# A change to a kernel

A Trainium2 kernel in raw Bass. Each change is traced through the code before it is run; then its result is given, and at the end why.

## The inputs

From the reference program:

~~~python
D_MODEL = 1024
BATCH = 1
SEQ = 128
DEPTH = 2
DEC_BATCH = 1
DEC_SEQ = 512
PAST_LEN = 128
GRID_W = 64
Q_BLOCK = 128
ROPE_BASE = 10000.0
NORM_EPS = 1e-6
HA = 4
DA = 64
HB = 4
NOPE = 64
ROPE_B = 32
VB = 128
Q_LORA = 192
KV_LORA = 128
HC = 8
NC = 64
W_LORA = 64
A_LORA = 64
G_LORA = 128
WKV_LN_EPS = 64e-5
WKV_DECAY_SCALE = 0.606531
HD = 8
PD = 64
G_SSM = 2
NS = 64
CHUNK = 128
D_INNER = HD * PD
CONV_CH = D_INNER + 2 * G_SSM * NS
F_FF = 2816
A_COLS = 3 * HA * 2 * DA
B_COLS = Q_LORA + KV_LORA + ROPE_B
C_COLS = 3 * HC * NC + 2 * W_LORA + 2 * A_LORA + G_LORA
D_COLS = D_INNER + CONV_CH + HD
MIX_WIDTH = HA * 2 * DA + HB * VB
kernel_name = 'hybrid_diffusion_trunk_step'
~~~

The reference program's inputs, by name, type and shape:

~~~text
x_prompt: float32 [1, 128, 1024]
x_sample: float32 [1, 512, 1024]
cache_l0_k: float32 [1, 4, 128, 128]
cache_l0_v: float32 [1, 4, 128, 128]
cache_l0_ckv: float32 [1, 128, 128]
cache_l0_kpe: float32 [1, 128, 32]
state_l1_wkv_fwd: float32 [1, 8, 64, 64]
state_l1_wkv_bwd: float32 [1, 8, 64, 64]
state_l1_ssm_fwd: float32 [1, 8, 64, 64]
state_l1_ssm_bwd: float32 [1, 8, 64, 64]
c: float32 [1, 1024]
c_ctx: float32 [1024]
ada_w_0: float32 [1024, 6144]
ada_b_0: float32 [6144]
norm1_0: float32 [1024]
norm2_0: float32 [1024]
ffn_up_0: float32 [1024, 5632]
ffn_conv_w_0: float32 [3, 5632]
ffn_conv_b_0: float32 [5632]
ffn_down_0: float32 [2816, 1024]
l0_w_in: float32 [1024, 1888]
l0_lambda_q1: float32 [64]
l0_lambda_k1: float32 [64]
l0_lambda_q2: float32 [64]
l0_lambda_k2: float32 [64]
l0_subln: float32 [128]
l0_q_norm: float32 [192]
l0_w_uq: float32 [192, 384]
l0_kv_norm: float32 [128]
l0_w_ukv: float32 [128, 768]
l0_w_out: float32 [1024, 1024]
ada_w_1: float32 [1024, 6144]
ada_b_1: float32 [6144]
norm1_1: float32 [1024]
norm2_1: float32 [1024]
ffn_up_1: float32 [1024, 5632]
ffn_conv_w_1: float32 [3, 5632]
ffn_conv_b_1: float32 [5632]
ffn_down_1: float32 [2816, 1024]
l1_w_in: float32 [1024, 3208]
l1_mu: float32 [1920]
l1_w0: float32 [2, 512]
l1_w2: float32 [2, 64, 512]
l1_a0: float32 [2, 512]
l1_a2: float32 [2, 64, 512]
l1_g2: float32 [128, 512]
l1_k_k: float32 [512]
l1_k_a: float32 [512]
l1_r_k: float32 [8, 64]
l1_ln_w: float32 [512]
l1_ln_b: float32 [512]
l1_conv_w: float32 [3, 768]
l1_conv_b: float32 [768]
l1_A_log: float32 [2, 8]
l1_dt_bias: float32 [2, 8]
l1_D: float32 [2, 8]
l1_gnorm: float32 [512]
l1_w_out: float32 [1024, 1024]
norm_f: float32 [1024]
~~~

## The kernel

This version passes the check below. Parts that the changes do not touch are left out, as marked.

~~~python
import math
from contextlib import ExitStack
import numpy as np
import concourse.bass as bass
from concourse import mybir
F32 = mybir.dt.float32
ALU = mybir.AluOpType
ACT = mybir.ActivationFunctionType
AXX = mybir.AxisListType.X
P = 128
D = 1024
KT = D // P
NL, NP_, NPAST = 512, 128, 128
NT = NL + NP_
NK = NT + NPAST
FF = 2816
FT = FF // P
HA, DA = 4, 64
HB, NOPE, ROPE, VB = 4, 64, 32, 128
QL, KVL = 192, 128
QK = NOPE + ROPE
HC, NC_ = 8, 64
HD, PD, NS = 8, 64, 64
# ... lines 24 to 29 stand in the diff
def param_columns():
    at, n = {}, 0
    for name, w in ([("cond", 2 * KT)] +
                    [(f"{k}{i}", w) for i in range(2) for k, w in
                     (("ada_b", 48), ("norm1", KT), ("norm2", KT), ("ffn_b", 2 * FT), ("ffn_w", 3 * 2 * FT))] +
                    [("norm_f", KT), ("lam", 4), ("subln", 1), ("q_norm", 2), ("kv_norm", 1),
# ... lines 36 to 41 left out
def const_columns():
    at, n = {}, 0
    for name, w in (("ident", P), ("blk", P), ("rotA", P), ("rotB", P), ("cosA", NL), ("sinA", NL),
                    ("cosB", NL), ("sinB", NL), ("gmask", 2 * P), ("armask", 4 * P), ("lev", 7 * 2 * P),
# ... lines 46 to 49 left out
def build(nc, t_in, t_out):
# ... lines 51 to 53 left out
    with ctx:
# ... lines 55 to 58 left out
        ps_all = ctx.enter_context(nc.psum_tensor("ps", [P, 8 * 512], F32))
        def bank(b, n=512, p0=0, p1=P):
            return ps_all[p0:p1, 512 * b:512 * b + n]
        ring = sb("ring", RING * SLOT)
        h_b = sb("h", KT * NT)
        merged_b = sb("merged", KT * NT)
        par = sb("par", NPAR)
        mods = sb("mods", 2 * 96)
        geff = sb("geff", 4 * 16)
        ones = sb("ones", P)
        ident = sb("ident", P)
        blk = sb("blk", P)
        stat = sb("stat", 2 * NT)
        sqb = sb("sqb", 2 * NT)
        small = sb("small", 160)
# ... lines 74 to 84 left out
        hn_b = take0(KT * NT)
        W0 = KT * NT
        def tile(buf, t, a=0, b=NT, n=NT):
            return buf[:, t * n + a:t * n + b]
        h = lambda t, a=0, b=NT: tile(h_b, t, a, b)
        hn = lambda t, a=0, b=NT: tile(hn_b, t, a, b)
        merged = lambda t, a=0, b=NT: tile(merged_b, t, a, b)
        def pc(name, i=0, w=1, p0=0, p1=P):
            return par[p0:p1, PC[name] + i:PC[name] + i + w]
        blocks = []
# ... lines 95 to 108 stand in the diff
                for b in range(FT // 2):
                    src = up.rearrange("(k p) c -> p k c", p=P)
                    blocks.append(("up", [(src[:, :, 256 * b:256 * b + 256], KT, 0, 256, 512),
                                          (src[:, :, FF + 256 * b:FF + 256 * b + 256], KT, 256, 256, 512)]))
                for b in range(KT):
                    blocks.append(("down", [(down[:, P * b:P * b + P].rearrange("(k p) c -> p k c", p=P), FT, 0, P, P)]))
        plan()
        full = [sem(f"block_loaded{i}") for i in range(RING)]
        parts_before = [[0] * (len(blocks) + 1) for _ in range(RING)]
        for n, (_, parts) in enumerate(blocks):
            for i in range(RING):
                parts_before[i][n + 1] = parts_before[i][n] + (len(parts) if n % RING == i else 0)
        released = []
        used = [0]
        def next_block(pe):
            n = used[0]
            used[0] += 1
            _, parts = blocks[n]
            pe.wait_ge(full[n % RING], 16 * parts_before[n % RING][n + 1])
            kt, width = parts[0][1], parts[0][4]
            return ring[:, (n % RING) * SLOT:(n % RING) * SLOT + kt * width].rearrange("p (k c) -> p k c", k=kt)
        S = {}
        def sg(name):
            if name not in S:
                S[name] = sem(name)
            return S[name]
# ... lines 135 to 148 left out
        def mm(pe, out, lhsT, rhs, first=True, last=True):
            return pe.matmul(out, lhsT, rhs, start=first, stop=last)
        def project(pe, pair, lhs, rhs, nk, p1=P, toks=SEG, p0=0):
            for k in range(nk):
                for a, b in toks:
                    ins = mm(pe, ps_all[p0:p1, 1024 * pair + a:1024 * pair + b], lhs(k), rhs(k, a, b),
                             k == 0, k == nk - 1)
# ... lines 156 to 186 stand in the diff
        def norm_act(act, n, shift, src=h, nt=KT, last=False):
            for t in range(nt):
                if t >= 2:
                    act.wait_ge(sg("norm_sum"), 8 * n + t - 1)
                if last:
                    pass
                act.activation(tile(sqb, t % 2), src(t), ACT.Square).then_inc(sg("norm_sq"), 1)
            act.wait_ge(sg("norm_sum"), 8 * n + 8)
            act.activation(stat[:, 0:NT], pair_ap(3), ACT.Sqrt, bias=small[:, 16:17], scale=1.0 / D)\
                .then_inc(sg("norm_root"), 1)
            if shift is not None:
                for t in range(nt):
                    act.wait_ge(sg("norm_scaled"), 8 * n + t + 1)
                    act.activation(hn(t, 0, NL), hn(t, 0, NL), ACT.Identity, bias=shift(t, 0)).then_inc(sg("hn_half"), 1)
                    act.activation(hn(t, NL, NT), hn(t, NL, NT), ACT.Identity, bias=shift(t, 1)).then_inc(sg("hn_ready"), 1)
        def norm_pe(pe, n):
            for t in range(KT):
                pe.wait_ge(sg("norm_sq"), 8 * n + t + 1)
                for a, b in SEG:
                    ins = mm(pe, pair_ap(3, a, b), ones[:, :], tile(sqb, t % 2, a, b), t == 0, t == KT - 1)
                ins.then_inc(sg("norm_sum"), 1)
        def norm_dve(dve, n, gain, ch, out=hn):
            dve.wait_ge(sg("norm_root"), n + 1)
            ch(dve.reciprocal(stat[:, NT:2 * NT], stat[:, 0:NT]))
            for t in range(KT):
                dve.scalar_tensor_tensor(out(t, 0, NL), h(t, 0, NL), gain(t, 0), stat[:, NT:NT + NL], ALU.mult, ALU.mult)
                dve.scalar_tensor_tensor(out(t, NL, NT), h(t, NL, NT), gain(t, 1), stat[:, NT + NL:2 * NT],
                                         ALU.mult, ALU.mult).then_inc(sg("norm_scaled"), 1)
        def g_eff(n):
            return lambda t, c: geff[:, 16 * n + 2 * t + c:16 * n + 2 * t + c + 1]
        res_no = [0]
        def residual_dve(dve, base, gate, ch):
            for m in range(KT):
                dve.wait_ge(sg("res_prod"), base + m + 1)
                dve.scalar_tensor_tensor(h(m, 0, NL), pair_ap(m % 2, 0, NL), gate(m, 0), h(m, 0, NL), ALU.mult, ALU.add)
                dve.scalar_tensor_tensor(h(m, NL, NT), pair_ap(m % 2, NL, NT), gate(m, 1), h(m, NL, NT),
                                         ALU.mult, ALU.add).then_inc(sg("res_done"), 1)
            dve.wait_ge(sg("res_done"), base + KT)
        def wout_pe(pe, base):
            for b in range(2):
                w = next_block(pe)
                for m in range(4):
# ... lines 229 to 231 left out
                    project(pe, n % 2, lambda k: w[:, k, P * m:P * m + P], merged, KT).then_inc(sg("res_prod"), 1)
                released.append((sg("res_prod"), base + 4 * b + 4))
# ... lines 234 to 237 left out
        def conv3_dve(dve, acc, psrc, w0, w2, ch, final=None):
            for i, (a, b) in enumerate(SEG):
                ch(dve.scalar_tensor_tensor(acc(a + 1, b), psrc(a, b - 1), w0, acc(a + 1, b), ALU.mult, ALU.add))
            for i, (a, b) in enumerate(SEG):
                ins = dve.scalar_tensor_tensor(acc(a, b - 1), psrc(a + 1, b), w2, acc(a, b - 1), ALU.mult, ALU.add)
# ... lines 243 to 246 left out
        def ffn_pe(pe, l):
            for b in range(FT // 2):
                w = next_block(pe)
                for i in range(2):
                    for half in range(2):
# ... lines 252 to 254 left out
                        project(pe, n % 2, lambda k: w[:, k, 256 * half + P * i:256 * half + P * i + P], hn, KT)\
                            .then_inc(sg("up_prod"), 1)
                released.append((sg("up_prod"), 2 * FT * l + 4 * b + 4))
            base = KT * (2 * l + 1)
            pe.wait_ge(sg("gated"), FT * (l + 1))
            for m in range(KT):
                w = next_block(pe)
# ... lines 262 to 264 left out
                released.append((sg("res_prod"), base + m + 1))
        def cw(l, tap, t):
            return pc(f"ffn_w{l}", tap * 2 * FT + t)
        def ffn_act(act, l):
            for m in range(FT):
                for half in range(2):
# ... lines 271 to 274 left out
                    act.activation(tile(cacc, 2 * (m % 2) + half), pair_ap(n % 2), ACT.Identity,
                                   bias=pc(f"ffn_b{l}", half * FT + m), scale=cw(l, 1, half * FT + m))\
# ... lines 277 to 280 left out
        def ffn_dve(dve, l, ch):
# ... lines 282 to 292 left out
            residual_dve(dve, KT * (2 * l + 1), lambda t, c: mod(l, 5, t, c), ch)
# ... lines 294 to 299 left out
        def stats_act(act, planned):
            i, c, items = planned
            for srcs, mat, scale, eps, outs in items:
# ... lines 303 to 310 left out
                act.activation(stat[:, (i % 2) * NT:(i % 2) * NT + NT], pair_ap(3), ACT.Sqrt,
                               bias=small[:, eps:eps + 1], scale=scale).then_inc(sg("st_root"), 1)
# ... lines 313 to 326 left out
        def stats_dve(dve, planned, ch):
            i, c, items = planned
            for srcs, mat, scale, eps, outs in items:
                dve.wait_ge(sg("st_root"), i + 1)
                st = stat[:, (i % 2) * NT:(i % 2) * NT + NT]
# ... lines 332 to 341 left out
        q_b, k_b, v_b = tk(4 * NT), tk(4 * NK), tk(6 * 512)
# ... lines 343 to 345 left out
        cosA, sinA, cosB, sinB, rotA, rotB = tk(NL), tk(NL), tk(NL), tk(NL), tk(P), tk(P)
        rt_b = tk(NL)
# ... lines 348 to 351 left out
        def rope(dve, x, x_raw, psum, cos, sin, ch, p0=0, p1=P, done=None):
            ch(dve.tensor_tensor(rt_b[p0:p1, :], psum, sin[p0:p1, :], ALU.mult))
            ch(dve.tensor_tensor(x, x, cos[p0:p1, :], ALU.mult))
            ins = dve.tensor_tensor(x, x, rt_b[p0:p1, :], ALU.add)
# ... lines 356 to 359 left out
        def mix0_pe(pe):
            n = 0
            for part in range(2):
                w = next_block(pe)
                for m in range(4):
                    if n >= 3:
                        pe.wait_ge(sg("m0_copied"), n - 2)
                    project(pe, n % 3, lambda k: w[:, k, P * m:P * m + P], hn, KT).then_inc(sg("m0_prod"), 1)
                    n += 1
                released.append((sg("m0_prod"), n))
            w = next_block(pe)
            for tt in range(5):
                pe.wait_ge(sg("m0_copied"), n - 2)
                for k in range(KT):
                    ins = mm(pe, bank(2 * (n % 3)), hn(k, P * tt, P * tt + P), w[:, k, :], k == 0, k == KT - 1)
                ins.then_inc(sg("m0_prod"), 1)
                n += 1
            released.append((sg("m0_prod"), n))
            w = next_block(pe)
            for c0, c1 in ((0, 128), (128, 192), (192, 320), (256, 352)):
                pe.wait_ge(sg("m0_copied"), n - 2)
                project(pe, n % 3, lambda k: w[:, k, c0:c1], hn, KT, p1=c1 - c0).then_inc(sg("m0_prod"), 1)
                n += 1
            released.append((sg("m0_prod"), n))
            pe.wait_ge(sg("m0_loaded"), 16 * 14)
            for m in range(8):
# ... lines 386 to 388 left out
                src = q(m, 0, NL) if m < 4 else kk_(m - 4, 0, NL)
                mm(pe, bank(m % 2), rotA[:, :], src).then_inc(sg("m0_rot"), 1)
            pe.wait_ge(sg("m0_roped"), 8)
            mm(pe, bank(0, 512, 0, QK), rotB[0:QK, 0:QK], kpe_b[0:QK, 0:NL]).then_inc(sg("m0_rot"), 1)
# ... lines 393 to 395 left out
            mm(pe, bank(0, 2), ones[0:64, :], small[0:64, 26:28]).then_inc(sg("lam_sum"), 1)
        low_norms = plan_stats([
            ([(tile(qd_b, 0), P), (qd_b[0:64, NT:2 * NT], 64)], ones, 1.0 / QL, 16,
             [(tile(qd_b, 0), tile(qd_b, 0), pc("q_norm", 0), P),
              (qd_b[0:64, NT:2 * NT], qd_b[0:64, NT:2 * NT], pc("q_norm", 1, 1, 0, 64), 64)]),
            ([(sqb[:, 0:NT] if False else merged(0), P)], ones, 1.0 / KVL, 16,
             [(merged(0), merged(0), pc("kv_norm"), P)])])
        def mix0_act(act):
            n = 0
            for m in range(8):
                act.wait_ge(sg("m0_prod"), n + 1)
                if m < 4:
                    act.activation(q(m), pair_ap(n % 3), ACT.Copy, scale=DA ** -0.5).then_inc(sg("m0_copied"), 1)
                else:
                    act.activation(kk_(m - 4, 0, NL), pair_ap(n % 3, 0, NL), ACT.Copy)
                    act.activation(kk_(m - 4, KP0, NK), pair_ap(n % 3, NL, NT), ACT.Copy).then_inc(sg("m0_copied"), 1)
                n += 1
            for tt in range(5):
                act.wait_ge(sg("m0_prod"), n + 1)
                slot = tt if tt < 4 else 5
                act.activation(v_b[:, 512 * slot:512 * slot + 512], bank(2 * (n % 3)), ACT.Copy).then_inc(sg("m0_copied"), 1)
                n += 1
            for i in range(4):
                act.wait_ge(sg("m0_prod"), n + 1)
                pp = n % 3
                if i == 0:
                    act.activation(tile(qd_b, 0), pair_ap(pp), ACT.Copy).then_inc(sg("m0_copied"), 1)
                elif i == 1:
                    act.activation(qd_b[0:64, NT:2 * NT], pair_ap(pp, 0, NT, 0, 64), ACT.Copy).then_inc(sg("m0_copied"), 1)
                elif i == 2:
                    act.activation(merged(0), pair_ap(pp), ACT.Copy).then_inc(sg("m0_copied"), 1)
                else:
                    act.activation(kpe_b[0:QK, 0:NL], pair_ap(pp, 0, NL, 0, QK), ACT.Copy)
                    act.activation(kpe_b[64:QK, KP0:NK], pair_ap(pp, NL, NT, 64, QK), ACT.Copy).then_inc(sg("m0_copied"), 1)
# ... lines 430 to 433 left out
            act.activation(small[:, 28:30], bank(0, 2), ACT.Exp).then_inc(sg("lam_exp"), 1)
        def mix0_dve(dve, ch):
            for m in range(9):
                dve.wait_ge(sg("m0_rot"), m + 1)
                if m < 8:
                    src = q(m, 0, NL) if m < 4 else kk_(m - 4, 0, NL)
                    rope(dve, src, src, bank(m % 2), cosA, sinA, ch, done=sg("m0_roped"))
                else:
                    x = kpe_b[64:QK, 0:NL]
# ... lines 443 to 445 left out
            ch(dve.tensor_copy(ckv_b[:, 0:NL], merged(0, 0, NL)))
            ch(dve.tensor_copy(ckv_b[:, KP0:NK], merged(0, NL, NT)))
            lp = par[0:64, PC["lam"]:PC["lam"] + 4].rearrange("p (a b) -> p a b", b=2)
            dve.tensor_tensor(small[0:64, 26:28], lp[:, :, 0], lp[:, :, 1], ALU.mult).then_inc(sg("lam_prod"), 1)
            lam_init = 0.8 - 0.6 * math.exp(0.0)
            dve.wait_ge(sg("lam_exp"), 1)
            ch(dve.tensor_tensor(small[:, NEGLAM:NEGLAM + 1], small[:, 29:30], small[:, 28:29], ALU.subtract))
            ch(dve.tensor_scalar(small[:, NEGLAM:NEGLAM + 1], small[:, NEGLAM:NEGLAM + 1], -lam_init, None, ALU.add))
            ch(dve.tensor_scalar(small[:, SUB8:SUB8 + 1], pc("subln"), 1.0 - lam_init, None, ALU.mult))
        def att_units():
            return [(hd, qt) for hd in range(4) for qt in range(5)]
        def att_pe(pe, g):
            maps = 2 - g
            units = att_units()
            x = f"att{g}_"
            def scores(u):
                hd, qt = units[u]
# ... lines 463 to 471 left out
                        ins = mm(pe, pair_ap(i % 2, 512, 640), lhs, key(512, 640))
                    else:
                        ins = mm(pe, pair_ap(i % 2, 0, P), lhs, key(KP0, NK))
                    ins.then_inc(sg(x + "scores"), 1)
            def transposes(u):
                hd, qt = units[u]
# ... lines 478 to 483 stand in the diff
                                       ident[:, :])
                ins.then_inc(sg(x + "turned"), 1)
            def values(hd):
                pe.wait_ge(sg(x + "turned_out"), 5 * hd + 5)
                if hd >= 1:
                    pe.wait_ge(sg(x + "out"), hd)
# ... lines 490 to 502 stand in the diff
            maps = 2 - g
            units = att_units()
            x = f"att{g}_"
            for u in range(len(units) + 2):
                if u < len(units):
                    hd, qt = units[u]
                    w = NT if qt < 4 else P
                    for s in range(maps):
# ... lines 511 to 516 left out
                        act.activation(pb, pair_ap(i % 2, 0, w), ACT.Exp, bias=small[:, c:c + 1],
                                       accum_out=small[:, c + 4:c + 5]).then_inc(sg(x + "exp"), 1)
                if 1 <= u <= len(units):
                    hd, qt = units[u - 1]
# ... lines 521 to 524 left out
                    if qt < 4:
                        dst = dT_b[:, o:o + 2560].rearrange("p (k q) -> p k q", k=5)
                        act.activation(dst[:, 0:4, P * qt:P * qt + P], bank(4).rearrange("p (k q) -> p k q", k=4), ACT.Copy)
                        act.activation(dst[:, 4, P * qt:P * qt + P], bank(5, P), ACT.Copy).then_inc(sg(x + "turned_out"), 1)
                    else:
                        act.activation(dTp_b[:, (hd % 2) * P:(hd % 2) * P + P], bank(4, P), ACT.Copy)\
                            .then_inc(sg(x + "turned_out"), 1)
                if u >= 2 and units[u - 2][1] == 4:
# ... lines 533 to 544 stand in the diff
                        i = maps * u + s
                        dve.wait_ge(sg(x + "scores"), i + 1)
# ... lines 547 to 552 stand in the diff
                    dve.wait_ge(sg(x + "exp"), maps * v + maps)
                    pb = pr_b[:, (v % 2) * 2 * NT:(v % 2) * 2 * NT + w]
                    c = 36 + (maps * v) % 4
                    ch(dve.reciprocal(small[:, c + 4:c + 4 + maps], small[:, c:c + maps]))
                    if g == 0:
                        pb2 = pr_b[:, (v % 2) * 2 * NT + NT:(v % 2) * 2 * NT + NT + w]
                        ch(dve.tensor_tensor(small[:, c + 5:c + 6], small[:, c + 5:c + 6], small[:, NEGLAM:NEGLAM + 1], ALU.mult))
                        ch(dve.tensor_scalar(pb, pb, small[:, c + 4:c + 5], None, ALU.mult))
                        dve.scalar_tensor_tensor(pb, pb2, small[:, c + 5:c + 6], pb, ALU.mult, ALU.add)\
                            .then_inc(sg(x + "probs"), 1)
                    else:
                        dve.tensor_scalar(pb, pb, small[:, c + 4:c + 5], None, ALU.mult).then_inc(sg(x + "probs"), 1)
        subln_norms = plan_stats([
            ([(merged(t), P)], ones, 1.0 / P, 16, [(merged(t), merged(t), small[:, SUB8:SUB8 + 1], P)]) for t in range(4)])
        def up0_pe(pe):
# ... lines 568 to 584 left out
            for hd in range(4):
# ... lines 586 to 588 left out
                mm(pe, bank(4 + hd % 2, 512, 0, QK), rotB[0:QK, 0:QK], q_b[0:QK, NT * hd:NT * hd + NL]).then_inc(sg("u0_rot"), 1)
        def up0_act(act):
            for hd in range(4):
                act.wait_ge(sg("u0_prod"), hd + 1)
                act.activation(q_b[0:QK, NT * hd:NT * hd + NT], pair_ap(hd % 2, 0, NT, 0, QK), ACT.Copy,
                               scale=QK ** -0.5).then_inc(sg("u0_copied"), 1)
            for hd in range(4):
                act.wait_ge(sg("u0_prod"), hd + 5)
                act.activation(k_b[0:64, NK * hd:NK * hd + NK], pair_ap(hd % 2, 0, NK, 0, 64), ACT.Copy)\
                    .then_inc(sg("u0_copied"), 1)
            for tt in range(6):
                act.wait_ge(sg("u0_prod"), tt + 9)
                act.activation(v_b[:, 512 * tt:512 * tt + 512], bank(2 * (tt % 2)), ACT.Copy).then_inc(sg("u0_copied"), 1)
# ... lines 602 to 604 left out
        def up0_dve(dve, ch):
            for hd in range(4):
                dve.wait_ge(sg("u0_rot"), hd + 1)
                x = q_b[64:QK, NT * hd:NT * hd + NL]
# ... lines 609 to 622 left out
        def mix1_pe(pe):
            n = 0
            for cols in (4, 4, 2, 4, 4, 4, 3):
                w = next_block(pe)
                for m in range(cols):
                    if n >= 3:
                        pe.wait_ge(sg("p1_done"), n - 2)
                    project(pe, n % 3, lambda k: w[:, k, P * m:P * m + P], hn, KT).then_inc(sg("p1_prod"), 1)
                    n += 1
                if cols == 2:
                    pe.wait_ge(sg("p1_done"), n - 2)
                    for i in range(4):
                        ins = project(pe, n % 3, lambda k: w[:, k, 256:264], hn, KT, p1=32 * i + 8, p0=32 * i)
                    ins.then_inc(sg("p1_prod"), 1)
                    n += 1
                released.append((sg("p1_prod"), n))
# ... lines 639 to 648 left out
        def p1_taps(n):
            _, _, i = p1_dst(n)
            if n < 10:
                return pc("conv_w", i), pc("conv_w", 6 + i), pc("conv_w", 12 + i), pc("conv_b", i)
            return (small[:, MUH + i:MUH + i + 1], small[:, MU1 + i:MU1 + i + 1], small[:, MUH + i:MUH + i + 1], 0.0)
        CONV_N = [n for n in range(4, 26) if n != 10]
        def mix1_act(act):
            act.activation(small[0:40, EXPA:EXPA + 1], pc("A_log", 0, 1, 0, 40), ACT.Exp).then_inc(sg("exp_A"), 1)
# ... lines 657 to 670 left out
        def mix1_dve(dve, ch):
            ch(dve.tensor_scalar(small[:, MUH:MUH + 15], pc("mu", 0, 15), 0.5, None, ALU.mult))
            ch(dve.tensor_scalar(small[:, KA1:KA1 + 4], pc("k_a", 0, 4), -1.0, 1.0, ALU.mult, ALU.add))
            ch(dve.tensor_tensor(small[:, DSUM:DSUM + 4], pc("Dskip", 0, 4), pc("Dskip", 4, 4), ALU.add))
            dve.tensor_scalar(small[:, MU1:MU1 + 15], pc("mu", 0, 15), -1.0, 1.0, ALU.mult, ALU.add).then_inc(sg("mu_ready"), 1)
            ch(dve.memset(dq_b[:, :], 0.0))
            c = 0
            for n in range(26):
# ... lines 679 to 681 left out
                elif n == 10:
                    dve.wait_ge(sg("p1_prod"), n + 1)
                    for i in range(4):
                        ins = dve.tensor_scalar(dq_b[32 * i:32 * i + 8, :], pair_ap(n % 3, 0, NT, 32 * i, 32 * i + 8),
                                                pc("dt_bias", 0, 1, 32 * i, 32 * i + 8), None, ALU.add)
# ... lines 687 to 708 left out
        def ssd_prep_dve(dve, ch):
# ... lines 710 to 713 left out
            ch(dve.tensor_tensor(dq_b[0:104, :], dq_b[0:104, :], spa[0:104, :], ALU.add))
            dve.wait_ge(sg("exp_A"), 1)
            ch(dve.tensor_scalar(dA[0:40, :], dq_b[0:40, :], small[0:40, EXPA:EXPA + 1], -1.0, ALU.mult, ALU.mult))
            ch(dve.tensor_tensor_scan(cumA[0:40, :], c_reset[0:40, :], dA[0:40, :], 0.0, ALU.mult, ALU.add))
# ... lines 718 to 720 left out
            dve.tensor_tensor(c3(dq_b, 32, 40), c3(dq_b, 32, 40), c3(cumA, 32, 40)[:, :, P - 1:P].to_broadcast([8, 5, P]),
                              ALU.add).then_inc(sg("dq_ready"), 1)
            for t in range(4):
                ch(dve.tensor_scalar(merged(4 + t), tile(xs_b, t), small[:, DSUM + t:DSUM + t + 1], None, ALU.mult))
# ... lines 725 to 901 left out
        def wkv_prep_act(act, j):
            stats_act(act, kk_norms[j])
            for d in range(2):
# ... lines 905 to 909 left out
                act.activation(ag_b[:, :], pair_ap(1), ACT.Sigmoid, bias=pc("a0", 4 * d + j)).then_inc(sg("wkv_sig"), 1)
                if d == 0:
                    act.wait_ge(sg("wkv_vt"), j + 1)
                    act.activation(vt_b[:, :], ps_all[:, 2048:2048 + NT], ACT.Copy).then_inc(sg("wkv_vtcp"), 1)
# ... lines 914 to 923 left out
        def wkv_prep_dve(dve, j, ch):
            dve.tensor_scalar(kk_b[:, :], k_(j), pc("k_k", j), None, ALU.mult).then_inc(sg("wkv_kx"), 1)
# ... lines 926 to 1017 left out
        def wkv_solve_act(act, j, g, between):
            grp = GROUPS[g]
            for a, s in enumerate(grp):
                act.wait_ge(sg("wkv_bkt"), step("act", "bkt"))
                k = kslot(j, g, a)
                act.activation(bkt_b[:, 512 * k:512 * k + 512], bank(0), ACT.Copy).then_inc(sg("wkv_bkcp"), 1)
            for a, s in enumerate(grp):
                act.wait_ge(sg("wkv_tv"), step("act", "tv"))
                act.activation(ts(a, 0, 512), bank(4 + 2 * a), ACT.Copy).then_inc(sg("wkv_t0"), 1)
# ... lines 1027 to 1029 left out
        def wkv_solve_dve(dve, j, g, ch, between):
# ... lines 1031 to 1033 left out
            for a, s in enumerate(grp):
# ... lines 1035 to 1047 left out
                dve.tensor_tensor(i4(kept(k, XFo)), i4(vs(a, 0, 512)), ident[:, :].unsqueeze(1).to_broadcast([P, 4, P]),
                                  ALU.add).then_inc(sg("wkv_x0"), 1)
            dve.wait_ge(sg("wkv_t0"), wkv_quads(j, g) + len(grp))
            for lev in range(1, 7):
                for a, s in enumerate(grp):
                    dve.wait_ge(sg("wkv_lt"), step("dve", "lt"))
                    dve.tensor_tensor(e2(vs(a, 0, 512)), e2(bank(a)),
                                      c_lev[:, 256 * lev:256 * lev + 256].unsqueeze(1).to_broadcast([P, 2, 256]), ALU.mult)\
# ... lines 1056 to 1058 left out
                for a, s in enumerate(grp):
                    if lev < 6:
                        dve.wait_ge(sg("wkv_tfull"), step("dve", "tv"))
                        dve.tensor_tensor(ts(a, 0, 512), ts(a, 0, 512), bank(4 + 2 * a), ALU.add).then_inc(sg("wkv_tcp"), 1)
                    dve.wait_ge(sg("wkv_vx"), step("dve", "vx"))
                    x = kept(kslot(j, g, a), XFo)
                    dve.tensor_tensor(x, x, bank(5 + 2 * a), ALU.add).then_inc(sg("wkv_xf" if lev == 6 else "wkv_xcp"), 1)
# ... lines 1066 to 1105 left out
        def wkv_apply_act(act, j, g):
            def pieces(a, s):
                def u0():
                    act.wait_ge(sg("wkv_u0"), step("act", "u0"))
                    act.activation(u0_b[:, :].rearrange("p (e x) -> p e x", e=2),
                                   ps_all[:, 1024:2048].rearrange("p (e x) -> p e x", e=2)[:, :, 0:P], ACT.Copy)\
                        .then_inc(sg("wkv_u0cp"), 1)
                def u():
                    act.wait_ge(sg("wkv_u"), step("act", "u"))
                    act.activation(u_b[:, :], bank(2, 256), ACT.Copy).then_inc(sg("wkv_ucp"), 1)
                return [u0, u, lambda: None]
            return [x for a, s in enumerate(GROUPS[g]) for x in pieces(a, s)]
        def wkv_apply_dve(dve, j, g, ch):
            def pieces(a, s):
# ... lines 1120 to 1131 left out
                def y():
                    dve.wait_ge(sg("wkv_y"), step("dve", "y"))
                    for e in range(2):
                        for d in range(2):
                            c = chunk_of(s, d)
                            yy = merged(j, P * c, P * c + P)[64 * e:64 * e + 64]
                            ch(dve.tensor_tensor(yy, yy, bank(2 + e)[64 * e:64 * e + 64, P * d:P * d + P], ALU.add))
                        sc = ssc_b[64 * e:64 * e + 64, :]
                        ch(dve.tensor_tensor(sc, sc, bank(2 + e)[64 * e:64 * e + 64, 256:384], ALU.add))
# ... lines 1141 to 1150 left out
        y_norms = plan_stats([([(merged(j), P)], blk, 1.0 / 64, 18, [(merged(j), merged(j), pc("ln_w", j), P)])
                              for j in range(4)])
        def post_pe(pe):
            for j in range(4):
                if j >= 1:
                    pe.wait_ge(sg("y_centred"), j)
                for a, b in SEG:
                    ins = mm(pe, pair_ap(0, a, b), blk[:, :], merged(j, a, b))
# ... lines 1159 to 1169 left out
        def post_dve(dve, ch):
            for j in range(4):
                dve.wait_ge(sg("y_mean"), j + 1)
                dve.scalar_tensor_tensor(merged(j), pair_ap(0), -1.0 / 64, merged(j), ALU.mult, ALU.add)\
# ... lines 1174 to 1176 left out
            for j in range(4):
                ch(dve.tensor_scalar(merged(j), merged(j), pc("ln_b", j), None, ALU.add))
                dve.scalar_tensor_tensor(kk_b[:, :], r_(j), pc("r_k", j), k_(j), ALU.mult, ALU.mult)\
                    .then_inc(sg("rk_ready"), 1)
                dve.wait_ge(sg("bonus"), j + 1)
                ch(dve.tensor_tensor(kk_b[:, :], pair_ap(0), v_(j), ALU.mult))
                ch(dve.tensor_tensor(merged(j), merged(j), kk_b[:, :], ALU.add))
                dve.tensor_tensor(merged(j), merged(j), pair_ap(1), ALU.mult).then_inc(sg("y_gated"), 1)
            dve.wait_ge(sg("y_gated"), 4)
        block = ctx.enter_context(nc.Block())
# ... lines 1187 to 1193 stand in the diff
            leave_phase(pe, PE_)
            att_pe(pe, 0)
            stats_pe(pe, subln_norms)
            leave_phase(pe, PE_)
            up0_pe(pe)
            leave_phase(pe, PE_)
            att_pe(pe, 1)
            leave_phase(pe, PE_)
            wout_pe(pe, 0)
            norm_pe(pe, 1)
# ... lines 1204 to 1210 stand in the diff
            leave_phase(pe, PE_)
            ssd_prep_pe(pe)
            ssd_pe(pe)
            pe.wait_ge(sg("od_gated"), 1)
            stats_pe(pe, od_norm)
            leave_phase(pe, PE_)
# ... lines 1217 to 1234 left out
        def _(act):
            act.wait_ge(sg("par_loaded"), 16 * npar_loads)
            act.activation(small[:, 0:16], pc("cond", 0, 16), ACT.Silu).then_inc(sg("cond_silu"), 1)
# ... lines 1238 to 1277 left out
            ffn_act(act, 1)
            act.wait_ge(sg("res_done"), 32)
            norm_act(act, 4, None)
        @block.vector
        def _(dve):
            ch = Chain(dve, "vector_chain")
            for col, val in ((16, EPS), (17, 1e-12), (18, 64e-5), (19, 1.0)):
# ... lines 1285 to 1291 stand in the diff
            att_dve(dve, 0, ch)
            stats_dve(dve, subln_norms, ch)
            leave_phase(dve, DVE_)
# ... lines 1295 to 1306 stand in the diff
            ssd_prep_dve(dve, ch)
            ssd_dve(dve, ch)
            stats_dve(dve, od_norm, ch)
            leave_phase(dve, DVE_)
            for j in range(4):
                if j == 0:
# ... lines 1313 to 1328 left out
            norm_dve(dve, 4, lambda t, c: pc("norm_f", t), ch)
        outs = [0]
        @block.gpsimd
        def _(pool):
            con = t_in["const"]
# ... lines 1334 to 1337 left out
            pool.dma_start(par[:, :], t_in["params"]).then_inc(sg("par_loaded"), 16)
            pool.dma_start(h_b[:, :].rearrange("p (t n) -> p t n", n=NT), t_in["xT"].rearrange("(t p) n -> p t n", p=P))\
                .then_inc(sg("par_loaded"), 16)
            pool.dma_start(ident[:, :], cs("ident")).then_inc(sg("par_loaded"), 16)
            pool.dma_start(blk[:, :], cs("blk")).then_inc(sg("par_loaded"), 16)
            pool.dma_start(cosA, cs("cosA")).then_inc(sg("par_loaded"), 16)
            for dst, src in ((sinA, cs("sinA")), (cosB, cs("cosB")), (sinB, cs("sinB")), (rotA, cs("rotA")), (rotB, cs("rotB")),
                             (wuq[:, 0:384], t_in["l0_w_uq"][0:P, :]), (wuq[0:64, 384:768], t_in["l0_w_uq"][P:QL, :]),
                             (wukv, t_in["l0_w_ukv"]),
                             (v_b[:, 2048:2560].rearrange("p (h d) -> p h d", h=4), t_in["cv"].rearrange("h t d -> t h d")),
                             (ckv_b[:, NL:NT], t_in["cckvT"]), (kpe_b[64:QK, NL:NT], t_in["ckpeT"])):
                pool.dma_start(dst, src).then_inc(sg("m0_loaded"), 16)
            pool.dma_start(k_b[:, :].rearrange("p (h n) -> p h n", h=4)[:, :, NL:NT], t_in["ckT"].rearrange("h d t -> d h t"))\
                .then_inc(sg("m0_loaded"), 16)
            pool.dma_start(rt_b[:, 0:P], cs("ident")).then_inc(sg("m0_loaded"), 16)
            pool.dma_start(rt_b[:, P:2 * P], cs("ident")).then_inc(sg("m0_loaded"), 16)
            leave_phase(pool, POOL_)
            store(t_out["k"].rearrange("h d t -> d h t"), k_b[:, :].rearrange("p (h n) -> p h n", h=4)[:, :, KP0:NK])
            store(t_out["v"], v_b[:, 2560:3072])
# ... lines 1357 to 1364 left out
            for dst, src in ((c_reset, cs("reset")), (c_selh, cs("selh")), (c_selr, cs("selr")), (c_gm, cs("gmask")),
                             (sst, t_in["ssm0"])):
                pool.dma_start(dst, src).then_inc(sg("ssd_loaded"), 16)
            for dst, src in ((w2s, t_in["l1_w2"].rearrange("i r n -> (i r) n")), (a2s, t_in["l1_a2"].rearrange("i r n -> (i r) n")),
                             (g2s, t_in["l1_g2"])):
# ... lines 1370 to 1375 left out
            for dst, src in ((c_ar, cs("armask")), (c_lev, cs("lev")), (c_reset2, cs("reset")), (s0_b, t_in["wkv0"])):
# ... lines 1377 to 1387 left out
        first_after_wkv = max(n for n, b in enumerate(blocks) if b[0] == "win") + 1
        @block.sync
        def _(sp):
            for n, (_, parts) in enumerate(blocks):
                if n == first_after_wkv:
                    sp.wait_ge(phase, 4 * WKV_LEFT)
                if n >= RING:
                    sp.wait_ge(*released[n - RING])
# ... lines 1396 to 1400 left out
def shape_constants():
# ... lines 1402 to 1408 left out
    put("ident", np.eye(P))
    put("blk", (i[:, None] // 64 == i[None, :] // 64))
    pos = np.arange(NL)
    row, col = (pos // 64).astype(np.float32), (pos % 64).astype(np.float32)
    def tables(dim, reps, offset):
        quarter = dim // 4
        inv = (np.float32(10000.0) ** (-np.arange(quarter, dtype=np.float32) / np.float32(quarter))).astype(np.float32)
        cos, sin = np.zeros((P, NL), np.float32), np.zeros((P, NL), np.float32)
# ... lines 1417 to 1444 left out
        for hd in range(8):
# ... lines 1446 to 1449 left out
def lay_out(inp):
# ... lines 1451 to 1456 left out
    for i in range(2):
        for k in ("ada_b", "norm1", "norm2"):
# ... lines 1459 to 1474 left out
    small = np.zeros((P, 2), np.float32)
    for base, d in ((0, 0), (32, 1), (64, 0), (96, 1)):
        small[base:base + 8, 0] = f["l1_dt_bias"][d]
    for base, d in ((0, 0), (32, 1)):
        small[base:base + 8, 1] = f["l1_A_log"][d]
# ... lines 1480 to 1496 left out
def kernel(**inputs):
# ... lines 1498 to 1501 left out
    t_in = {k: nc.dram_tensor("in_" + k, v.shape, mybir.dt.from_np(v.dtype), kind="ExternalInput").ap()
# ... lines 1503 to 1514 left out
~~~

## The check

Each version is built for the chip and then run in the instruction-level simulator with its race detector on. The run must end, and the outputs must be finite and agree with the reference within bounds. A version can fail by a data race, a semaphore race, a deadlock, NaN or inf, wrong values, a read of memory that it has not written, or a refusal by the build. The simulator fills memory that was never written with NaN and refuses most reads of bytes that still belong to an earlier tile.

## Change 1, to the kernel above

~~~diff
--- before.py
+++ after.py
@@ -24,6 +24,7 @@
 NCH = NT // P
 DEC = 0.606531
 EPS = 1e-6
+ADA_FIRST = 4
 RING = 2
 SLOT = 4096
 SEG = ((0, NL), (NL, NT))
@@ -95,14 +96,20 @@
         def kblock(src, c0, c1):
             return [(src[:, c0:c1].rearrange("(k p) c -> p k c", p=P), KT, 0, c1 - c0, c1 - c0)]
         def plan():
+            def ada(l, b):
+                blocks.append(("ada", kblock(t_in[f"ada_w_{l}"], 512 * b, 512 * b + 512)))
             for l in range(2):
-                for b in range(12):
-                    blocks.append(("ada", kblock(t_in[f"ada_w_{l}"], 512 * b, 512 * b + 512)))
+                if l == 0:
+                    for b in range(ADA_FIRST):
+                        ada(0, b)
                 win = t_in[f"l{l}_w_in"]
                 cuts = ((0, 512), (512, 1024), (1024, 1536), (1536, 1888)) if l == 0 else \
                     ((1920, 2432), (2432, 2944), (2944, 3208), (0, 512), (512, 1024), (1024, 1536), (1536, 1920))
                 for a, b in cuts:
                     blocks.append(("win", kblock(win, a, b)))
+                if l == 0:
+                    for n in range(ADA_FIRST, 24):
+                        ada(n // 12, n % 12)
                 for b in range(2):
                     blocks.append(("wout", kblock(t_in[f"l{l}_w_out"], 512 * b, 512 * b + 512)))
                 up, down = t_in[f"ffn_up_{l}"], t_in[f"ffn_down_{l}"]
@@ -156,31 +163,43 @@
             return ins
         def pair_ap(pair, a=0, b=NT, p0=0, p1=P):
             return ps_all[p0:p1, 1024 * pair + a:1024 * pair + b]
-        def ada_pe(pe, l):
-            pe.wait_ge(sg("cond_silu"), 1)
-            for b in range(12):
-                w = next_block(pe)
-                for m in range(4):
-                    for k in range(KT):
-                        ins = mm(pe, bank(5)[:, 2 * (4 * b + m):2 * (4 * b + m) + 2], w[:, k, P * m:P * m + P],
-                                 small[:, 2 * k:2 * k + 2], k == 0, k == KT - 1)
-                ins.then_inc(sg("ada_block"), 1)
-                released.append((sg("ada_block"), 12 * l + b + 1))
-        def ada_dve(dve, l, ch):
-            dve.wait_ge(sg("ada_block"), 12 * (l + 1))
+        ada_rows_bank = lambda n: 7 if n >= ADA_FIRST else 6 + n % 2
+        ada_cols_bank = lambda n: 7 if n >= ADA_FIRST else 5
+        ada_row = lambda n: stat[0:2, 512 * (n % 2):512 * (n % 2) + 512]
+        ada_w = {}
+        def ada_products(pe, n, ks):
+            if ks[0] == 0:
+                ada_w[n] = next_block(pe)
+                if n >= ADA_FIRST:
+                    pe.wait_ge(sg("ada_taken"), n)
+            for k in ks:
+                ins = mm(pe, bank(ada_rows_bank(n), 512, 0, 2), small[:, 2 * k:2 * k + 2], ada_w[n][:, k, :],
+                         k == 0, k == KT - 1)
+            if ks[-1] == KT - 1:
+                ins.then_inc(sg("ada_rows"), 1)
+                released.append((sg("ada_rows"), n + 1))
+        def ada_turn(pe, n):
+            pe.wait_ge(sg("ada_rowed"), n + 1)
+            if n >= 1:
+                pe.wait_ge(sg("ada_taken"), n)
+            for m in range(4):
+                ins = mm(pe, bank(ada_cols_bank(n))[:, 2 * m:2 * m + 2], ada_row(n)[:, P * m:P * m + P], ident[0:2, 0:2])
+            ins.then_inc(sg("ada_cols"), 1)
+        def ada_take_rows(dve, n):
+            dve.wait_ge(sg("ada_rows"), n + 1)
+            dve.tensor_copy(ada_row(n), bank(ada_rows_bank(n), 512, 0, 2)).then_inc(sg("ada_rowed"), 1)
+        def ada_take_cols(dve, n):
+            l, b = n // 12, n % 12
+            dve.wait_ge(sg("ada_cols"), n + 1)
+            dve.tensor_tensor(mods[:, 8 * n:8 * n + 8].rearrange("p (m c) -> p m c", c=2),
+                              bank(ada_cols_bank(n), 8).rearrange("p (m c) -> p m c", c=2),
+                              pc(f"ada_b{l}", 4 * b, 4).unsqueeze(2).to_broadcast([P, 4, 2]), ALU.add)\
+                .then_inc(sg("ada_taken"), 1)
+        def ada_gain(dve, l, i, ch):
             md = mods[:, 96 * l:96 * l + 96].rearrange("p (m c) -> p m c", c=2)
-            ch(dve.tensor_tensor(md, bank(5, 96).rearrange("p (m c) -> p m c", c=2),
-                                 pc(f"ada_b{l}", 0, 48).unsqueeze(2).to_broadcast([P, 48, 2]), ALU.add))
-            for i in range(2):
-                g = geff[:, 16 * (2 * l + i):16 * (2 * l + i) + 16].rearrange("p (m c) -> p m c", c=2)
-                ch(dve.tensor_scalar(g, md[:, 24 * i + 8:24 * i + 16, :], 1.0, None, ALU.add))
-                ins = dve.tensor_tensor(g, g, pc(f"norm{i + 1}{l}", 0, KT).unsqueeze(2).to_broadcast([P, KT, 2]),
-                                        ALU.mult)
-                if i == 0:
-                    ch(ins)
-                else:
-                    ins.then_inc(sg("mods_ready"), 1)
-            dve.wait_ge(sg("mods_ready"), l + 1)
+            g = geff[:, 16 * (2 * l + i):16 * (2 * l + i) + 16].rearrange("p (m c) -> p m c", c=2)
+            ch(dve.tensor_scalar(g, md[:, 24 * i + 8:24 * i + 16, :], 1.0, None, ALU.add))
+            ch(dve.tensor_tensor(g, g, pc(f"norm{i + 1}{l}", 0, KT).unsqueeze(2).to_broadcast([P, KT, 2]), ALU.mult))
         def mod(l, part, t, c):
             o = 96 * l + 2 * (8 * part + t) + c
             return mods[:, o:o + 1]
@@ -478,6 +497,8 @@
                 pe.wait_ge(sg(x + "probs"), u + 1)
                 if u >= 1:
                     pe.wait_ge(sg(x + "turned_out"), u)
+                if u >= 6:
+                    pe.wait_ge(sg(x + "out"), (u - 1) // 5)
                 pb = pr_b[:, (u % 2) * 2 * NT:(u % 2) * 2 * NT + NT]
                 for kt in range(5 if qt < 4 else 1):
                     ins = pe.transpose(bank(4)[:, P * kt:P * kt + P] if kt < 4 else bank(5, P), pb[:, P * kt:P * kt + P],
@@ -490,13 +511,18 @@
                 for kt in range(5):
                     mm(pe, bank(6), v_b[:, 512 * kt + P * hd:512 * kt + P * hd + P],
                        dT_b[:, (hd % 2) * 2560 + 512 * kt:(hd % 2) * 2560 + 512 * kt + 512], kt == 0, kt == 4)
-                mm(pe, bank(7, P), v_b[:, 512 * 5 + P * hd:512 * 5 + P * hd + P],
+                mm(pe, bank(5)[:, P:2 * P], v_b[:, 512 * 5 + P * hd:512 * 5 + P * hd + P],
                    dTp_b[:, (hd % 2) * P:(hd % 2) * P + P]).then_inc(sg(x + "values"), 1)
             for u in range(len(units) + 2):
+                n = ADA_FIRST + 10 * g + u // 2
                 if u < len(units):
                     scores(u)
+                if u % 2 == 0 and 2 <= u <= len(units):
+                    ada_turn(pe, n - 1)
                 if 1 <= u <= len(units):
                     transposes(u - 1)
+                if u < len(units):
+                    ada_products(pe, n, range(4 * (u % 2), 4 * (u % 2) + 4))
                 if u >= 2 and units[u - 2][1] == 4:
                     values(units[u - 2][0])
         def att_act(act, g):
@@ -533,12 +559,15 @@
                     hd = units[u - 2][0]
                     act.wait_ge(sg(x + "values"), hd + 1)
                     act.activation(merged(4 * g + hd, 0, NL), bank(6), ACT.Copy)
-                    act.activation(merged(4 * g + hd, NL, NT), bank(7, P), ACT.Copy).then_inc(sg(x + "out"), 1)
+                    act.activation(merged(4 * g + hd, NL, NT), bank(5)[:, P:2 * P], ACT.Copy).then_inc(sg(x + "out"), 1)
         def att_dve(dve, g, ch):
             maps = 2 - g
             units = att_units()
             x = f"att{g}_"
             for u in range(len(units) + 1):
+                n = ADA_FIRST + 10 * g + u // 2
+                if u % 2 == 0 and u >= 2:
+                    ada_take_rows(dve, n - 1)
                 if u < len(units):
                     w = NT if units[u][1] < 4 else P
                     for s in range(maps):
@@ -547,6 +576,8 @@
                         c = 32 + (i % 4)
                         dve.tensor_reduce(small[:, c:c + 1], pair_ap(i % 2, 0, w), AXX, ALU.max, negate=True)\
                             .then_inc(sg(x + "max"), 1)
+                if u % 2 == 0 and u >= 2:
+                    ada_take_cols(dve, n - 1)
                 if u >= 1:
                     v = u - 1
                     w = NT if units[v][1] < 4 else P
@@ -1187,7 +1218,12 @@
         npar_loads = 5
         @block.tensor
         def _(pe):
-            ada_pe(pe, 0)
+            pe.wait_ge(sg("cond_silu"), 1)
+            ada_products(pe, 0, range(KT))
+            for n in range(1, ADA_FIRST):
+                ada_products(pe, n, range(KT))
+                ada_turn(pe, n - 1)
+            ada_turn(pe, ADA_FIRST - 1)
             norm_pe(pe, 0)
             pe.wait_ge(sg("hn_ready"), 8)
             mix0_pe(pe)
@@ -1204,7 +1240,6 @@
             pe.wait_ge(sg("hn_ready"), 16)
             ffn_pe(pe, 0)
             leave_phase(pe, PE_)
-            ada_pe(pe, 1)
             norm_pe(pe, 2)
             pe.wait_ge(sg("hn_ready"), 24)
             mix1_pe(pe)
@@ -1285,7 +1320,13 @@
                 ch(dve.memset(small[:, col:col + 1], val))
             dve.memset(ones[:, :], 1.0).then_inc(sg("eps_ready"), 1)
             dve.wait_ge(sg("par_loaded"), 16 * npar_loads)
-            ada_dve(dve, 0, ch)
+            ada_take_rows(dve, 0)
+            for n in range(1, ADA_FIRST):
+                ada_take_rows(dve, n)
+                ada_take_cols(dve, n - 1)
+            ada_take_cols(dve, ADA_FIRST - 1)
+            dve.wait_ge(sg("ada_taken"), ADA_FIRST)
+            ada_gain(dve, 0, 0, ch)
             norm_dve(dve, 0, g_eff(0), ch)
             mix0_dve(dve, ch)
             leave_phase(dve, DVE_)
@@ -1295,12 +1336,14 @@
             up0_dve(dve, ch)
             leave_phase(dve, DVE_)
             att_dve(dve, 1, ch)
+            dve.wait_ge(sg("ada_taken"), 24)
+            for l, i in ((0, 1), (1, 0), (1, 1)):
+                ada_gain(dve, l, i, ch)
             leave_phase(dve, DVE_)
             residual_dve(dve, 0, lambda t, c: mod(0, 2, t, c), ch)
             norm_dve(dve, 1, g_eff(1), ch)
             ffn_dve(dve, 0, ch)
             leave_phase(dve, DVE_)
-            ada_dve(dve, 1, ch)
             norm_dve(dve, 2, g_eff(2), ch)
             mix1_dve(dve, ch)
             leave_phase(dve, DVE_)
~~~

### Trace

1. The hunks in order.
- Constants: `ADA_FIRST = 4`.
- `plan()`: block order becomes ada 0..3, four win blocks, ada 4..23, wout. Layer 1 loses its ada blocks.
- `ada_pe`/`ada_dve` become `ada_products`, `ada_turn`, `ada_take_rows`, `ada_take_cols` and `ada_gain`. They touch banks 5, 6, 7, `stat[0:2, 0:1024]`, `mods`, `geff` and semaphores `ada_rows`, `ada_rowed`, `ada_cols`, `ada_taken`.
- `transposes`: new wait on `out` from u = 6.
- `values`: the prompt-token product moves from bank 7 to `bank(5)[:, P:2 * P]`. The PE loop gains ada work.
- `att_act`: reads `bank(5)[:, P:2 * P]`.
- `att_dve`: row and column takes.
- PE and DVE main programs: first four ada blocks at the start, `ada_pe(pe, 1)` and `ada_dve(dve, 1, ch)` removed, gains after attention 1.

2. Does PE consume blocks in planned order? PE takes ada 0..3, then the four of `mix0_pe`. In attention g it takes `4 + 10 * g + u // 2` for u = 0..19: 4..13, then 14..23. `up0_pe` has lines left out, but its weights `wuq` and `wukv` come by separate loads. Then comes wout. Each `released.append` happens at the last k, before the following `next_block`, so entries stay in block order. One block is 8*512 = 4096 columns, exactly `SLOT`. The ring holds.

3. Are the products legal and right? `small[:, 2k:2k+2]` is a 128x2 stationary operand and `ada_w[n][:, k, :]` is 128x512 moving, giving [2, 512], one bank. The turn has lhsT [2, 128] and rhs `ident[0:2, 0:2]`, giving [128, 2] at columns 2m. Block n then fills `mods[:, 8n:8n+8]`; n = 12 starts at 96, layer 1's base. The bias slice is `4 * b`, four wide. These agree with the old layout. `ident` arrives under `par_loaded`, which ACT awaits before `cond_silu`, which PE awaits.

4. Start-up. PE does products 0 (bank 6), products 1 (bank 7), turn 0 (`ada_rowed` >= 1), products 2 (bank 6, already copied), turn 1 (`ada_rowed` >= 2, `ada_taken` >= 1), and finally turn 3. DVE does rows 0, rows 1, cols 0, rows 2, cols 1, rows 3, cols 2, cols 3. Rows 2 overwrites stat row 0 only after cols 0 awaited `ada_cols` >= 1, so turn 0 has read it. Each wait has an earlier producer. `norm_pe` reuses banks 6 and 7 after turn 3, which needed `ada_rowed` >= 4. ACT's Sqrt write to `stat` follows `norm_sum`, issued by PE after turn 3, and PE matmuls complete in order. `ada_gain(0, 0)` reads columns 16..31, blocks 2 and 3, under `ada_taken` >= 4.

5. Bank 7 inside attention. At u = 0, products 4 waits for `ada_taken` >= 4; k 4..7 follow at u = 1. Matmuls between them go to other banks, since `values` left bank 7, so the accumulation bits survive. At u = 2 turn 4 waits for `ada_rowed` >= 5, then products 5 waits for `ada_taken` >= 5. At u = 20 turn 13 runs, and DVE's loop reaches 20 too. Rows, columns and the next rows are serialized throughout.

6. Could the new waits deadlock? At u = 2 DVE's rows 4 needs PE's products from u = 1, which lie after transposes(0), needing `probs` 1, given by DVE at its u = 1. Then turn 4 and cols 4 follow. For the added wait, transposes(6) at PE u = 7 needs `out` >= 1; values(0) was issued at u = 6, and ACT reaches that copy at its u = 6 after exp(6) and the unit-5 copy. transposes(11) needs `out` >= 2 from values(1) at u = 11. No cycle appears in the printed lines.

7. Bank 5 now has two users: transposes in columns 0..127 and values in 128..255. The `out` read of bank 5 against the next transposes: u = 6 gives (6-1)//5 = 1 and u = 11 gives 2, so that side is ordered. The next values(hd) waits for `out` >= hd.

8. Is the values write ordered with ACT's read of the transposes? values(0) is issued at u = 6. Just before it, in the same trip, PE issues transposes(5). Unit 5 is (1, 0), qt < 4, so kt = 4 writes `bank(5, P)` and `turned` becomes 6. ACT then reads `bank(5, P)` and raises `turned_out` to 6. But values(0) waits only for `turned_out` >= `5 * hd + 5` = 5, which covers units 0..4. The matmul into `bank(5)[:, P:2 * P]` may therefore run while ACT copies unit 5 out of bank 5.

9. Does another edge close it? Between transposes(5) and values(0) PE runs `ada_products(7, 0..3)`, waiting for `ada_taken` >= 7. DVE gives that before the `probs` of unit 5, hence before ACT's copy; it orders nothing. The five bank 6 matmuls only add delay. The `out` wait is absent for hd = 0 and covers older units for hd = 1, 2. The same gap stands at u = 11 and 16; at hd = 3 no later unit exists. The columns are disjoint, but the Trainium skill's PSUM page says a TensorE write and a ScalarE read of one bank and quadrant collide even on disjoint columns. Formerly this product sat in bank 7, so the weaker wait sufficed.

10. Remaining places. Entering subln stats, PE writes pair 3; transposes(19) needed `probs` 20, which DVE issues after cols 13, so bank 7 is free. `small[:, 0:16]` was still read by the old layer-1 ada products after these phases, so it stays intact. The three later gains follow `ada_taken` >= 24 and precede `norm_dve(dve, 1, ...)`. ACT's lines 1238 to 1277 are left out; nothing printed there depends on `mods_ready`.

11. Weighing. Values, block order and progress hold. The one fault is the bank 5 pair: PE's values(hd) write against ACT's copy of unit 5hd+5, for hd = 0, 1, 2 in both attentions. No semaphore orders it, though long matmuls usually separate the two in time and the bytes are disjoint. The forecast is a PSUM bank conflict reported as a race, with a pass possible if only overlapping bytes or actual timing count.

Verdict before the run: it fails with a data race (chance of passing: 35 in 100).

### Result

The version failed with a data race.

~~~text
PsumBankConflict: PSUM bank conflict (core 0): Activation READ(ps) and the earlier PE WRITE(ps) both use PSUM bank 5, partitions 0-31, and nothing orders them: the earlier instruction is PE instruction #410 and engine Activation is only synchronized with PE instructions through #400.
Prior Instruction I-562 :  PE Matmult out=[dt.float32@ps_set+2688:[[4096, 128], [1, 128]]] in=[dt.float32@work_set+21504:[[30800, 128], [1, 128]], dt.float32@work_set+13312:[[30800, 128], [1, 128]]] start_tensor_calc=True stop_tensor_calc=True tile_size=(128, 128) tile_position=(0, 0)  update:S[att0_values]++1
Current Instruction I-7979 : ACT Activation out=[dt.float32@work_set+20992:[[30800, 128], [1, 128]]] in=[dt.float32@ps_set+2560:[[4096, 128], [1, 128]], 0, 1, 0] func=ActivationFunctionType.Copy  update:S[att0_turned_out]++1
~~~

## Trying a fix

Steps 8 and 9 found this fault. The PE write, #410 raising `att0_values`, starts at element 2688, bank 5 column 128; the ACT read raising `att0_turned_out` starts at 2560, column 0. ACT knows PE only through #400. `values(hd)` must also wait for the copy of unit 5hd+5.

~~~diff
--- before.py
+++ after.py
@@ -506,5 +506,5 @@
                 ins.then_inc(sg(x + "turned"), 1)
             def values(hd):
-                pe.wait_ge(sg(x + "turned_out"), 5 * hd + 5)
+                pe.wait_ge(sg(x + "turned_out"), min(5 * hd + 6, len(units)))
                 if hd >= 1:
                     pe.wait_ge(sg(x + "out"), hd)
~~~

The counts become 6, 11, 16 and 20, so every copy from bank 5 precedes the values write in both attentions; the existing `out` wait orders the other side. The transposes and scores those copies need stand earlier in PE's order. The risk is a left-out ACT wait: if the copy of unit 5hd+5 waited for `values(hd)`, a cycle would form. The two halves of `dT_b` and `dTp_b` make that unlikely. No other bank 5 conflict appears in print. Chance of passing: 88 in 100.

The patched version passed the check.

The run confirms the new count; the patched version was not run on a chip. The patch cures the fault but adds more order than needed: the five bank 6 matmuls also wait. In the forecast, "every copy from bank 5 precedes the values write" is too wide: copies after unit 5hd+5 follow it. The reasoning about ACT's waits guessed at left-out lines; no deadlock showed.

## Why change 1 failed

The Trainium skill's PSUM page gives the deciding rule: two engines in one bank and quadrant need ordering even on disjoint columns. Before the change, attention used bank 5 for the fifth transpose alone, guarded by the `turned_out` wait in `transposes`, and the prompt-token product had bank 7. By that page a chip would be harmed if the accesses overlap, with `PSUM_COLLISION` and wrong reads; this was not run.

The trace in hindsight. The trace's forecast was right. Step 8 decided it, and step 9 ruled out the other edges; recounted, their numbers and the gaps at u = 6, 11 and 16 hold. Step 11's allowance that a pass was possible "if only overlapping bytes or actual timing count" is settled: the checker goes by bank and by ordering. Step 2's statement on `up0_pe` and step 10's on `mods_ready` in ACT's lines 1238 to 1277 rested partly on left-out lines; the patched version's pass supports them in the simulator only.

To carry over. When a matmul output is moved into a PSUM bank that another product already uses, recompute its semaphore waits against every other engine's read or write of that bank in the same 32-partition quadrants, including reads of a product issued earlier in the same loop trip, even where the columns are disjoint.
